# A change to a kernel

A Trainium2 kernel in Tile. Each change is traced through the code before it is run; then its result is given, and at the end why.

## The inputs

From the reference program:

~~~python
D_MODEL = 1024
BATCH = 1
SEQ = 1024
DEPTH = 2
N_META = 16
BLOCK = 128
PAD = BLOCK - N_META
MLA_HEADS = 8
MLA_NOPE = 64
MLA_ROPE = 32
MLA_QK = MLA_NOPE + MLA_ROPE
MLA_V = 64
Q_LORA = 384
KV_LORA = 256
ROPE_BASE = 10000.0
FOX_HEADS = 8
FOX_DIM = 64
CONV_WIDTH = 3
D_FF = 4 * D_MODEL
EPS = 1e-6
NEG = -1e30
N_EVEN = (DEPTH + 1) // 2
N_ODD = DEPTH // 2
ATTN_SPLITS = (Q_LORA, KV_LORA, MLA_ROPE, FOX_HEADS * FOX_DIM, FOX_HEADS * FOX_DIM, FOX_HEADS * FOX_DIM, FOX_HEADS)
ATTN_IN = Q_LORA + KV_LORA + MLA_ROPE + 3 * FOX_HEADS * FOX_DIM + FOX_HEADS
MIX_OUT = MLA_HEADS * MLA_V + FOX_HEADS * FOX_DIM
kernel_name = "hybrid_mla_fox_shortconv_trunk"
_drawn_inputs = setup_inputs
def setup_inputs(seed: int = 0) -> dict:
    key = jax.random.key(seed)
    ks = iter(jax.random.split(key, 32))
    def nrm(shape, scale):
        return jax.random.normal(next(ks), shape, jnp.float32) * scale
    def gain(shape):
        return 1.0 + 0.02 * jax.random.normal(next(ks), shape, jnp.float32)
    out_scale = (2.0 * DEPTH) ** -0.5
    return {
        "x": nrm((BATCH, SEQ, D_MODEL), 1.0),
        "meta_tokens": nrm((N_META, D_MODEL), 1.0),
        "g_mix": gain((DEPTH, D_MODEL)),
        "g_mlp": gain((DEPTH, D_MODEL)),
        "w_in_attn": nrm((N_EVEN, D_MODEL, ATTN_IN), D_MODEL ** -0.5),
        "g_cq": gain((N_EVEN, Q_LORA)),
        "w_uq": nrm((N_EVEN, Q_LORA, MLA_HEADS * MLA_QK), Q_LORA ** -0.5),
        "g_ckv": gain((N_EVEN, KV_LORA)),
        "w_ukv": nrm((N_EVEN, KV_LORA, MLA_HEADS * (MLA_NOPE + MLA_V)), KV_LORA ** -0.5),
        "g_q_mla": gain((N_EVEN, MLA_QK)),
        "g_k_mla": gain((N_EVEN, MLA_QK)),
        "g_q_fox": gain((N_EVEN, FOX_DIM)),
        "g_k_fox": gain((N_EVEN, FOX_DIM)),
        "b_forget": 2.0 + nrm((N_EVEN, FOX_HEADS), 0.1),
        "w_out_attn": nrm((N_EVEN, MIX_OUT, D_MODEL), MIX_OUT ** -0.5 * out_scale),
        "w_in_conv": nrm((N_ODD, D_MODEL, 3 * D_MODEL), D_MODEL ** -0.5),
        "conv_w": nrm((N_ODD, CONV_WIDTH, D_MODEL), CONV_WIDTH ** -0.5),
        "w_out_conv": nrm((N_ODD, D_MODEL, D_MODEL), D_MODEL ** -0.5 * out_scale),
        "w_mlp_up": nrm((DEPTH, D_MODEL, D_FF), D_MODEL ** -0.5),
        "w_mlp_down": nrm((DEPTH, D_FF, D_MODEL), D_FF ** -0.5 * out_scale),
    }
def setup_inputs(seed=0):
    import zlib
    import numpy as np
    out = dict(_drawn_inputs(seed))
    spreads = {}
    factors = {'g_mix': 3.743,
     'g_mlp': 3.4,
     'g_cq': 8.0,
     'g_ckv': 8.0,
     'g_q_mla': 8.0,
     'g_k_mla': 8.0,
     'g_q_fox': 8.0,
     'g_k_fox': 8.0,
     'b_forget': 64.0}
    for name, (base, spread) in spreads.items():
        noise = np.random.default_rng([zlib.crc32(name.encode()), seed]).standard_normal(out[name].shape)
        drawn = base * np.exp(spread * noise) if base else spread * noise
        out[name] = __import__('jax').numpy.asarray(drawn.astype(out[name].dtype))
    for name, factor in factors.items():
        out[name] = (out[name] * factor).astype(out[name].dtype)
    return out
~~~

## The kernel

This version passes the check below. Parts that the changes do not touch are left out, as marked.

~~~python
from contextlib import ExitStack
import numpy as np
import concourse.bass as bass
import concourse.tile as tile
from concourse import mybir
from concourse.masks import make_identity
from concourse._compat import with_exitstack
F32 = mybir.dt.float32
BF16 = mybir.dt.bfloat16
F32R = mybir.dt.float32r
AF = mybir.ActivationFunctionType
ALU = mybir.AluOpType
AX = mybir.AxisListType
PSUM = bass.MemoryType.PSUM
DRAM = bass.MemoryType.DRAM
P = 128
D = 1024
KD = 8
NM = 16
NT = 1040
C0 = 14
NC = NT - C0
NTT = 9
EPS = 1e-6
NEG = -1e30
BIG = 3.0e38
NQL, NKL = 384, 256
DFF = 4096
LAG = 3
ORDER = [(1, 2, 3, 4, 5, 6, 7, 8)] * 16
NS = 6
NPT = 10
FR = 28 / 56
LR = 1.3
PRE = 0
BT = 3
EV = lambda j, n: n % 3 == 0
TT = [(P * i, P) for i in range(8)] + [(1024, 16)]
def _split(n, most):
    parts = -(-n // most)
    w = -(-n // parts)
    w += w % 2
    return [(a, min(n, a + w)) for a in range(0, n, w)]
@with_exitstack
def trunk(ctx: ExitStack, tc: tile.TileContext, a: dict, out: bass.AP):
    nc = tc.nc
    V, S, G, T = nc.vector, nc.scalar, nc.gpsimd, nc.tensor
    def mm(ps, l, r, first, last):
        T.matmul(ps, lhsT=l, rhs=r, start=first, stop=last)
    def f(t):
        return t.bitcast(F32)
    def f32r(t):
        return t.bitcast(F32R)
    const = ctx.enter_context(tc.tile_pool(name="const", bufs=1))
    small = ctx.enter_context(tc.tile_pool(name="small", bufs=3))
    S.preload_act_table_set("natural_log_exp_and_others")
    ident = const.tile([P, P], F32, name="ident")
    make_identity(nc, ident)
    ones = const.tile([P, P], F32, name="ones")
    G.memset(ones, 1.0)
    gain = const.tile([P, 4, KD], F32, name="gain")
    nc.sync.dma_start(out=gain, in_=a["gain"])
    def rsqrt(out, var, n, scale, shape, tag, pool=small, w=None):
        e = V
        v = pool.tile(shape, F32, name="rs" + tag + "v")[:n]
        v = v if w is None else v[:, :w]
        e.tensor_scalar(out=v, in0=var, scalar1=scale, scalar2=EPS, op0=ALU.mult, op1=ALU.add)
        y = pool.tile(shape, F32, name="rs" + tag + "y")[:n]
        y = y if w is None else y[:, :w]
        S.activation(out=y, in_=v, func=AF.Ln)
        S.activation(out=y, in_=y, func=AF.Exp, scale=-0.5)
        t = pool.tile(shape, F32, name="rs" + tag + "t")[:n]
        t = t if w is None else t[:, :w]
        e.tensor_tensor(out=t, in0=y, in1=y, op=ALU.mult)
        e.tensor_tensor(out=t, in0=t, in1=v, op=ALU.mult)
        e.tensor_scalar(out=t, in0=t, scalar1=-0.5, scalar2=1.5, op0=ALU.mult, op1=ALU.add)
        e.tensor_tensor(out=out, in0=y, in1=t, op=ALU.mult)
    outs = ExitStack()
    with ExitStack() as att:
        ac = att.enter_context(tc.tile_pool(name="ac", bufs=1, side="right"))
        r = ac.tile([P, NTT], F32, name="r")
        kpe = ac.tile([P, NTT, 32], F32, name="kpe")
        sspe = ac.tile([P, NTT], F32, name="sspe")
        lat = ac.tile([P, 2, NTT], F32, name="lat")
        G.memset(lat, 1.0)
        lf = ac.tile([P, NTT, 8], F32, name="lf")
        G.memset(lf, 0.0)
        G.memset(kpe, 0.0)
        F0 = ac.tile([16, 8], F32, name="F0")
        Fq = ac.tile([P, 8, 8], F32, name="Fq")
        dr = ctx.enter_context(tc.tile_pool(name="dr", bufs=1, space=DRAM))
        frow_d = dr.tile([8, NT], F32, name="frow_d")
        c_d = dr.tile([NT, NQL + NKL], F32, name="c_d")
        mix_d = [dr.tile([P, NC], F32, name=f"mix_d{p}") for p in range(8)]
        fop_d = [dr.tile([8, P, NT], F32, name=f"fop_d{w}") for w in range(2)]
        qk_d = [dr.tile([8, P, NTT, 96], F32, name=f"qk_d{w}") for w in range(2)]
        v_d = [dr.tile([4, P, NTT, P], F32, name=f"v_d{w}") for w in range(2)]
        h_d = [dr.tile([P, NC], F32, name=f"h_d{m}") for m in range(KD)]
        op = att.enter_context(tc.tile_pool(name="op", bufs=8, side="right", reuse_waits="tile"))
        psum = att.enter_context(tc.tile_pool(name="psA", bufs=1, space=PSUM))
        banks = {"sc": 3, "tr": 3, "pq": 1, "av": 1}
        def bank(tag):
            return psum.tile([P, 512], F32, name=tag, bufs=banks[tag])
        with ExitStack() as s1:
            hg = s1.enter_context(tc.tile_pool(name="hg", bufs=1, side="right"))
            wst = s1.enter_context(tc.tile_pool(name="wst", bufs=4, side="right"))
            wsp = s1.enter_context(tc.tile_pool(name="wsp", bufs=11, side="right"))
            jk = s1.enter_context(tc.tile_pool(name="jk", bufs=2, side="right"))
            def weight(name, N, k):
                raw = wst.tile([P, 512], F32, name="wraw")[:, :N]
                nc.sync.dma_start(out=raw, in_=a[name][:, k, :])
                h = wsp.tile([P, 512], F32R, name="wH")[:, :N]
                l = wsp.tile([P, 512], F32R, name="wL")[:, :N]
                V.tensor_copy(out=h, in_=raw)
                G.tensor_tensor(out=l, in0=raw, in1=f(h), op=ALU.subtract)
                return h, l
            def weights(name, N):
                w = [weight(name, N, k) for k in range(KD)]
                return [x[0] for x in w], [x[1] for x in w]
            xs = ExitStack()
            xp = xs.enter_context(tc.tile_pool(name="xp", bufs=1))
            acc = [xp.tile([P, 9 * P], F32, name=f"acc{n}") for n in range(2)]
            for t, e in zip(acc, (G, V)):
                e.memset(t, 0.0)
            H, L, W0 = [], [], []
            part = [bank(t)[:, :296] for t in ("sc", "sc", "sc", "tr", "tr", "tr", "pq")]
            for k in range(KD):
                xk = xp.tile([P, NT], F32, name="xk", bufs=3)
                h = hg.tile([P, NT], F32R, name=f"hgH{k}")
                l = hg.tile([P, NT], F32R, name=f"hgL{k}")
                g = gain[:, 0, k:k + 1]
                cuts = (0, 256, 512, NT) if k == 0 else (0, NT)
                for n in range(len(cuts) - 1):
                    c = slice(cuts[n], cuts[n + 1])
                    nc.sync.dma_start(out=xk[:, c], in_=a["xT"][k][:, c])
                    if n == 0:
                        W0.append(weight("w_g0", 296, k))
                    S.activation(out=h[:, c], in_=xk[:, c], func=AF.Copy, scale=g)
                    V.scalar_tensor_tensor(out=l[:, c], in0=xk[:, c], scalar=g, in1=f(h)[:, c], op0=ALU.mult, op1=ALU.subtract)
                sq = xp.tile([P, NT], F32, name="xsq", bufs=2)
                S.activation(out=sq, in_=xk, func=AF.Square)
                (G, V)[k % 2].tensor_tensor(out=acc[k % 2][:, :NT], in0=acc[k % 2][:, :NT], in1=sq, op=ALU.add)
                H.append(h)
                L.append(l)
                for i in range(7):
                    for n, (x, w) in enumerate(((h, W0[k][0]), (h, W0[k][1]), (l, W0[k][0]))):
                        mm(part[i], x[:, P * i:P * i + P], w, k == 0 and n == 0, k == KD - 1 and n == 2)
            cs = ac.tile([P, NTT, 32], F32, name="cs")
            nc.scalar.dma_start(out=cs, in_=a["cossin"])
            grope = ac.tile([P, 2, 32], F32, name="grope")
            nc.scalar.dma_start(out=grope, in_=a["g_rope"].partition_broadcast(P))
            bfor = ac.tile([P, 8], F32, name="bfor")
            nc.scalar.dma_start(out=bfor, in_=a["b_forget"].partition_broadcast(P))
            gfox = ac.tile([P, 2, 64], F32, name="gfox")
            nc.scalar.dma_start(out=gfox, in_=a["g_fox"].partition_broadcast(P))
            gmla = ac.tile([P, 2], F32, name="gmla")
            V.memset(gmla, 1.0)
            nc.scalar.dma_start(out=gmla[0:64, :], in_=a["g_nope"])
            gc = ac.tile([P, 5], F32, name="gc")
# ... lines 160 to 162 left out
            for w in range(2):
                tb = ac.tile([P, NTT, 4, 16], F32, name=f"tab{w}")
                g1 = grope[:, w, 0:16].unsqueeze(1).broadcast_to([P, NTT, 16])
                g2 = grope[:, w, 16:32].unsqueeze(1).broadcast_to([P, NTT, 16])
                for n, (x0, g) in enumerate(((0, g1), (0, g2), (16, g2), (16, g1))):
                    V.tensor_tensor(out=tb[:, :, n, :], in0=cs[:, :, x0:x0 + 16], in1=g, op=ALU.mult)
                tab.append(tb)
            zmask = ac.tile([P, NT], BF16, name="zmask")
            G.memset(zmask, 0.0)
            G.affine_select(out=zmask[:, 912:], in_=zmask[:, 912:], compare_op=ALU.is_ge, fill=NEG, base=0,
                            pattern=[[-1, P]], channel_multiplier=1)
            identb = ac.tile([P, P], BF16, name="identb")
            V.tensor_copy(out=identb, in_=ident)
            maskb = zmask[:, 912:]
            tri = ac.tile([P, P], F32, name="tri")
            G.memset(tri, 1.0)
            G.affine_select(out=tri, in_=tri, compare_op=ALU.is_ge, fill=0.0, base=0, pattern=[[1, P]], channel_multiplier=-1)
            pss = bank("av")
            V.tensor_tensor(out=acc[0], in0=acc[0], in1=acc[1], op=ALU.add)
            for i in range(NTT):
# ... lines 183 to 185 left out
            r2 = small.tile([P, NTT], F32, name="r2", bufs=1)
            V.tensor_tensor(out=r2, in0=r, in1=r, op=ALU.mult)
            def project(i, WH, WL, N):
                t0, m = TT[i]
                ps = bank("sc")[:m, :N]
                n = 0
                for k in range(KD):
                    for x, w in ((H, WH), (H, WL), (L, WH)):
                        mm(ps, x[k][:, t0:t0 + m], w[k], n == 0, n == 23)
                        n += 1
                return ps
            def latent(ps, i, m, n, c0, which):
                j = jk.tile([P, 512], F32, name="jk")[:m, :n]
                S.activation(out=j, in_=ps, func=AF.Square, accum_out=lat[:m, which, i:i + 1])
                j = jk.tile([P, 512], F32, name="cr")[:m, :n]
                V.tensor_copy(out=j, in_=ps)
                nc.sync.dma_start(out=c_d[TT[i][0]:TT[i][0] + m, c0:c0 + n], in_=j)
            W = [x[0] for x in W0], [x[1] for x in W0]
            for i, (t0, m) in enumerate(TT):
                ps = part[i] if i < 7 else project(i, *W, 296)
                latent(ps[:, 0:NKL], i, m, NKL, NQL, 1)
                V.tensor_copy(out=kpe[:m, i, :], in_=ps[:, 256:288])
                V.tensor_copy(out=lf[:m, i, :], in_=ps[:, 288:296])
            V.tensor_tensor(out=kpe, in0=kpe, in1=r.unsqueeze(2).broadcast_to([P, NTT, 32]), op=ALU.mult)
            V.tensor_tensor(out=lf, in0=lf, in1=r.unsqueeze(2).broadcast_to([P, NTT, 8]), op=ALU.mult)
            V.tensor_tensor(out=lf, in0=lf, in1=bfor.unsqueeze(1).broadcast_to([P, NTT, 8]), op=ALU.add)
            fx = ExitStack()
            fp = fx.enter_context(tc.tile_pool(name="fp", bufs=1, reuse_waits="tile"))
            sh = [P, NTT, 8]
            az = fp.tile(sh, F32, name="az", bufs=1)
# ... lines 216 to 219 left out
            den = fp.tile(sh, F32, name="den", bufs=1)
# ... lines 221 to 223 left out
            s2 = fp.tile(sh, F32, name="s2", bufs=1)
# ... lines 225 to 231 left out
            j = fp.tile([P, NTT, 32], F32, name="pesq", bufs=1)
            V.tensor_tensor(out=j, in0=kpe, in1=kpe, op=ALU.mult)
            V.tensor_reduce(out=sspe, in_=j, axis=AX.X, op=ALU.add)
            kro = fp.tile([P, NTT, 32], F32, name="kro", bufs=1)
            V.tensor_tensor(out=kro, in0=kpe, in1=tab[1][:, :, 0:2, :].rearrange("p t a b -> p t (a b)"), op=ALU.mult)
            for w in range(2):
                V.tensor_tensor(out=j[:, :, 16 * w:16 * w + 16], in0=kpe[:, :, 16 - 16 * w:32 - 16 * w],
                                in1=tab[1][:, :, 2 + w, :], op=ALU.mult)
            V.tensor_tensor(out=kpe[:, :, 0:16], in0=kro[:, :, 0:16], in1=j[:, :, 0:16], op=ALU.subtract)
            V.tensor_tensor(out=kpe[:, :, 16:32], in0=kro[:, :, 16:32], in1=j[:, :, 16:32], op=ALU.add)
            W = weights("w_g1", NQL)
            for i, (t0, m) in enumerate(TT):
                ps = project(i, *W, NQL)
                latent(ps, i, m, NQL, 0, 0)
            for w, n in ((0, NQL), (1, NKL)):
                V.tensor_tensor(out=lat[:, w], in0=lat[:, w], in1=r2, op=ALU.mult)
                rsqrt(lat[:, w], lat[:, w], P, 1.0 / n, [P, NTT], "r")
                V.tensor_tensor(out=lat[:, w], in0=lat[:, w], in1=r, op=ALU.mult)
            frow = fp.tile([8, NT], F32, name="frow", bufs=1)
            pre = fp.tile([P, NTT, 8], F32, name="pre", bufs=1)
            G.memset(pre[:, 0, :], 0.0)
            for i in range(1, NTT):
                G.tensor_tensor(out=pre[:, i, :], in0=pre[:, i - 1, :], in1=lf[:, i - 1, :], op=ALU.add)
            pq = bank("av")
            for i0, i1 in ((0, 4), (4, 8), (8, 9)):
                ps = bank("tr")
                n = 0
                for i in range(i0, i1):
                    m = TT[i][1]
                    mm(ps[0:8, n:n + m], lf[:, i, :], tri[:, :m], True, False)
                    mm(ps[0:8, n:n + m], pre[:, i, :], ones[:, :m], False, True)
                    n += m
                V.tensor_copy(out=frow[:, P * i0:P * i0 + n], in_=ps[0:8, 0:n])
            T.transpose(pq[0:16, 64:72], frow[:, 0:16], ident[0:8, 0:8])
            for j_ in range(8):
                T.transpose(pq[:, 8 * j_:8 * j_ + 8], frow[:, 16 + P * j_:16 + P * j_ + P], ident[0:8, 0:8])
            V.tensor_copy(out=Fq.rearrange("p a b -> p (a b)"), in_=pq[:, 0:64])
            V.tensor_copy(out=F0, in_=pq[0:16, 64:72])
            V.tensor_scalar(out=frow, in0=frow, scalar1=-1.0, scalar2=None, op0=ALU.mult)
            nc.sync.dma_start(out=frow_d, in_=frow)
            fx.close()
            fs = s1.enter_context(tc.tile_pool(name="fs", bufs=2, reuse_waits="tile"))
            late = []
            def turn(w, t0, m, hl):
                ts = fs.tile([P, 8, P], F32, name="ts")
                for h0 in (0, 4):
                    pt = bank("tr")
                    for h in range(4):
                        T.transpose(pt[:, P * h:P * h + m], f(hl)[:, h0 + h, :], ident[:m, :m])
                    o = f32r(ts)[:, h0:h0 + 4, :m]
                    x = pt.rearrange("p (h t) -> p h t", t=P)[:, :, :m]
                    if h0:
                        V.tensor_copy(out=o, in_=x)
                    else:
                        S.copy(out=o, in_=x)
                nc.sync.dma_start(out=fop_d[w].rearrange("h p t -> p h t")[:, :, t0:t0 + m], in_=ts[:, :, :m])
            for w in range(2):
                W = weights(f"w_g{2 + w}", 512)
                for i, (t0, m) in enumerate(TT):
                    ps = project(i, *W, 512)
                    j = jk.tile([P, 512], F32, name="jk")[:m]
                    S.activation(out=j, in_=ps, func=AF.Square)
                    ss = small.tile([P, 8], F32, name="fss")[:m]
                    V.tensor_reduce(out=ss, in_=j.rearrange("p (h d) -> p h d", d=64), axis=AX.X, op=ALU.add)
                    V.tensor_scalar(out=ss, in0=ss, scalar1=r2[:m, i:i + 1], scalar2=None, op0=ALU.mult)
                    rr = small.tile([P, 8], F32, name="frr")[:m]
                    rsqrt(rr, ss, m, 1.0 / 64, [P, 8], "f")
                    V.tensor_scalar(out=rr, in0=rr, scalar1=r[:m, i:i + 1], scalar2=None, op0=ALU.mult)
                    x = jk.tile([P, 512], F32, name="cr")[:m].rearrange("p (h d) -> p h d", d=64)
                    V.tensor_tensor(out=x, in0=ps.rearrange("p (h d) -> p h d", d=64),
                                    in1=rr.unsqueeze(2).broadcast_to([m, 8, 64]), op=ALU.mult)
                    G.tensor_tensor(out=x, in0=x, in1=gfox[:m, w].unsqueeze(1).broadcast_to([m, 8, 64]), op=ALU.mult)
                    hl = fs.tile([P, 8, P], F32R, name="hl", bufs=3)[:m]
                    S.copy(out=hl[:, :, 0:64], in_=x)
                    G.tensor_tensor(out=hl[:, :, 64:128], in0=x, in1=f(hl)[:, :, 0:64], op=ALU.subtract)
                    late.append((w, t0, m, hl))
                    if len(late) > 2:
                        turn(*late.pop(0))
            W = weights("w_g4", 512)
            for i, (t0, m) in enumerate(TT):
                ps = project(i, *W, 512)
                if late:
                    turn(*late.pop(0))
                x = jk.tile([P, 512], F32, name="cr")[:m]
                S.activation(out=x, in_=ps, func=AF.Copy, scale=r[:m, i:i + 1])
                nc.scalar.dma_start(out=v_d[0].rearrange("r p i d -> p r i d")[:m, :, i], in_=x.rearrange("p (r d) -> p r d", d=P))
        tm = att.enter_context(tc.tile_pool(name="tm", bufs=2, side="right", reuse_waits="tile"))
        awork = att.enter_context(tc.tile_pool(name="awork", bufs=1, side="right", reuse_waits="tile"))
        Sb = [awork.tile([P, 9 * P], F32, name=f"Sb{n}") for n in range(NS)]
        wet = [0] * NS
        scount = [0]
        S0 = awork.tile([16, 16, 16], F32, name="S0")
        bias0 = awork.tile([16, 8, 16], F32, name="bias0")
        MS = 96.0 ** -0.5
        hq, vt = {}, {}
        def operand():
            return op.tile([P, NT], F32, name="op")
        def tokens(t, src):
            nc.sync.dma_start(out=t[:, 0:8], in_=src[:, 0:8])
            nc.sync.dma_start(out=t[0:16, 8], in_=src[0:16, 8])
        def values_load(h):
            if h % 2 == 0:
                vt[h // 2] = tm.tile([P, NTT, P], F32, name="v")
                tokens(vt[h // 2], v_d[1 - h // 8][h % 8 // 2])
        def first_scores(h, bias0, scale):
            ps = bank("sc")
            pp = hq[h][0]
            for x, (Q, K) in enumerate(pp):
                mm(ps[:, :256], Q[:, 0:P], K[:, 0:256], x == 0, x == len(pp) - 1)
            V.scalar_tensor_tensor(out=S0[:, h, :], in0=ps[0:16, 0:16], scalar=scale, in1=bias0, op0=ALU.mult, op1=ALU.add)
        def fox_prep(h):
            Q, K1, K2, nf = [operand() for _ in range(4)]
            w = h % 8
            nc.sync.dma_start(out=Q, in_=fop_d[0][w])
            nc.sync.dma_start(out=K1, in_=fop_d[1][w])
            nc.sync.dma_start(out=K2[0:64], in_=fop_d[1][w, 64:128])
            nc.sync.dma_start(out=K2[64:128], in_=fop_d[1][w, 0:64])
            nc.sync.dma_start(out=nf, in_=frow_d[w].partition_broadcast(P))
            Q, K1, K2 = f32r(Q), f32r(K1), f32r(K2)
            hq[h] = [(Q, K1), (Q, K2)], nf
# ... lines 352 to 357 left out
        def mla_prep(h):
# ... lines 359 to 361 left out
            for w in range(2):
                x.append(tm.tile([P, NTT, 96], F32, name=f"tm{w}"))
                tokens(x[w], qk_d[w][h])
            yield
            for w in range(2):
                h_, l_ = [f32r(operand()) for _ in range(2)]
                for i0, i1 in ((0, 4), (4, 8), (8, 9)):
                    ps = bank("tr")
                    for i in range(i0, i1):
                        m = TT[i][1]
                        T.transpose(ps[:96, P * (i - i0):P * (i - i0) + m], x[w][:m, i], ident[:m, :m])
                    n = sum(TT[i][1] for i in range(i0, i1))
                    c = slice(P * i0, P * i0 + n)
                    S.activation(out=h_[:96, c], in_=ps[:96, :n], func=AF.Copy, scale=gmla[:96, w:w + 1])
                    V.scalar_tensor_tensor(out=l_[:96, c], in0=ps[:96, :n], scalar=gmla[:96, w:w + 1], in1=f(h_)[:96, c],
                                           op0=ALU.mult, op1=ALU.subtract)
                    yield
                ops += [h_[:96], l_[:96]]
# ... lines 380 to 382 left out
        def softmax(h, j):
# ... lines 384 to 393 left out
            mx = small.tile([P, 4], F32, name="mx", bufs=6)
            n = 0
            for c0, c1 in _split(nk, 512):
                ps = bank("sc")
                w = max(c1 - c0, 256)
                dg = fox and c1 > q0
# ... lines 400 to 410 left out
            if fox:
                t = Fq[:, j - 1, h - 8:h - 7]
                nm = small.tile([P, 1], F32, name="nm", bufs=6)
                V.tensor_scalar(out=nm, in0=mx[:, n - 1:n], scalar1=t, scalar2=t, op0=ALU.subtract, op1=ALU.add)
            ls = small.tile([P, 1], F32, name="ls", bufs=6)
            S.activation(out=sb[:, :nk], in_=sb[:, :nk], func=AF.Exp, bias=nm, scale=-1.0, accum_out=ls)
# ... lines 417 to 420 left out
        def transposes(h, j, sb):
# ... lines 422 to 424 left out
            if j == base + 1:
                pts[h] = [[awork.tile([P, BT, 256], F32, name="pt", bufs=NPT) for _ in range(-(-(hv[1] + 1) // BT))]
                          for hv in halves]
            pt, jj = pts[h][x], halves[x].index(j)
            for b0 in range(0, j + 1, BT):
                b1 = min(j + 1, b0 + BT)
                ps = bank("tr")
                for b in range(b0, b1):
                    T.transpose(ps[:, P * (b - b0):P * (b - b0) + P], sb[:, P * b:P * b + P], ident)
                o = pt[b0 // BT][:, :b1 - b0, P * jj:P * jj + P]
                i = ps[:, :P * (b1 - b0)].rearrange("p (b q) -> p b q", q=P)
                if EV(j, b0 // BT):
                    V.tensor_copy(out=o, in_=i)
                else:
                    S.copy(out=o, in_=i)
            if j == base + 4:
                values(h, halves, pts.pop(h))
        def values(h, halves, pt):
            av = bank("av")
            v = vt[h // 2]
            plans = [[(i, P, 0, 256) for i in range(ja)] + [(i, P, 128, 256) for i in range(ja, jb)]
# ... lines 446 to 452 left out
            o = awork.tile([P, 256], F32, name="mixo", bufs=3)
            S.copy(out=o, in_=av[:, 0:256])
            dst = mix_d[h // 2][64 * (h % 2):64 * (h % 2) + 64]
            c = 2 + P * (halves[0][0] - 1)
# ... lines 457 to 459 left out
        def first_attend(h0):
            s0 = S0[:, h0:h0 + 8, :]
            v0 = awork.tile([16, 4, P], F32, name="v0")
            nc.sync.dma_start(out=v0, in_=v_d[1 - h0 // 8].rearrange("r p i d -> p r i d")[0:16, :, 0])
            mx0 = small.tile([16, 8], F32, name="mx0", bufs=1)
            V.tensor_reduce(out=mx0, in_=s0, axis=AX.X, op=ALU.max)
            V.tensor_tensor(out=s0, in0=s0, in1=mx0.unsqueeze(2).broadcast_to([16, 8, 16]), op=ALU.subtract)
            S.activation(out=s0, in_=s0, func=AF.Exp)
            V.tensor_reduce(out=mx0, in_=s0, axis=AX.X, op=ALU.add)
            V.reciprocal(out=mx0, in_=mx0)
            V.tensor_tensor(out=s0, in0=s0, in1=mx0.unsqueeze(2).broadcast_to([16, 8, 16]), op=ALU.mult)
            ps = bank("tr")
            for h in range(8):
                T.transpose(ps[0:16, 16 * h:16 * h + 16], s0[:, h, :], ident[:16, :16])
            pt0 = awork.tile([16, 8, 16], F32, name="pt0")
            V.tensor_copy(out=pt0.rearrange("p a b -> p (a b)"), in_=ps[0:16, 0:128])
            av = bank("av")
            for h in range(8):
                x = h % 2
                mm(av[64 * x:64 * x + 64, 2 * (h // 2):2 * (h // 2) + 2], v0[:, h // 2, 64 * x:64 * x + 64],
                   pt0[:, h, 14:16], True, True)
            o = awork.tile([P, 8], F32, name="mix0", bufs=1)
# ... lines 482 to 484 left out
        lat2 = ac.tile([P, 2, NTT], F32, name="lat2")
        spe = ac.tile([P, 2, NTT], F32, name="spe")
        V.tensor_tensor(out=lat2, in0=lat, in1=lat, op=ALU.mult)
        V.tensor_scalar(out=lat2, in0=lat2, scalar1=1.0 / 96, scalar2=None, op0=ALU.mult)
        V.memset(spe, EPS)
        V.tensor_scalar(out=spe[:, 1], in0=sspe, scalar1=1.0 / 96, scalar2=EPS, op0=ALU.mult, op1=ALU.add)
        def latent_heads():
            with ExitStack() as st:
                mw = st.enter_context(tc.tile_pool(name="mw", bufs=2, reuse_waits="tile"))
                for which, (k0, K, d) in enumerate(((0, 3, 96), (3, 2, 64))):
                    n4 = (4 * 96, 512)[which]
                    WH = mw.tile([P, 2304], F32R, name="mwH", bufs=1)[:, :2 * K * n4].rearrange("p (k n) -> p k n", k=K)
                    WL = mw.tile([P, 2304], F32R, name="mwL", bufs=1)[:, :2 * K * n4].rearrange("p (k n) -> p k n", k=K)
                    for k in range(K):
                        raw = mw.tile([P, 1024], F32, name="mraw")[:, :2 * n4]
                        nc.sync.dma_start(out=raw, in_=a[("w_uq", "w_ukv")[which]][k])
                        g = gc[:, k0 + k:k0 + k + 1]
                        S.activation(out=WH[:, k], in_=raw, func=AF.Copy, scale=g)
                        V.scalar_tensor_tensor(out=WL[:, k], in0=raw, scalar=g, in1=f(WH)[:, k], op0=ALU.mult, op1=ALU.subtract)
                        yield
                    cs_ = [None] * (NTT + 1)
                    def turn(i):
                        t0, m = TT[i]
                        cn = mw.tile([P, NQL], F32, name="cn")[:m, :P * K]
                        nc.sync.dma_start(out=cn, in_=c_d[t0:t0 + m, P * k0:P * (k0 + K)])
                        ps = bank("tr")
                        for k in range(K):
                            T.transpose(ps[:, P * k:P * k + m], cn[:, P * k:P * k + P], ident[:m, :m])
                        cH = mw.tile([P, 3, P], F32R, name="cH")[:, :K, :m]
                        cL = mw.tile([P, 3, P], F32R, name="cL")[:, :K, :m]
                        x = ps.rearrange("p (k t) -> p k t", t=P)[:, :K, :m]
                        S.copy(out=cH, in_=x)
                        V.tensor_tensor(out=cL, in0=x, in1=f(cH), op=ALU.subtract)
                        cs_[i] = cH, cL
                    turn(0)
                    for i, (t0, m) in enumerate(TT):
                        if i + 1 < NTT:
                            turn(i + 1)
                            yield
                        cH, cL = cs_[i]
                        qk = mw.tile([P, 8, 96], F32, name="qk")[:m]
                        ss = small.tile([P, 8], F32, name="mss")[:m]
                        if which:
                            vv = mw.tile([P, 512], F32, name="vv")[:m]
                        for quad in range(2):
                            ps = bank("pq")[:m, :n4]
                            n = 0
                            for k in range(K):
                                for x, w in ((cH, WH), (cH, WL), (cL, WH)):
                                    mm(ps, x[:, k], w[:, k, quad * n4:quad * n4 + n4], n == 0, n == 3 * K - 1)
                                    n += 1
                            hs = slice(4 * quad, 4 * quad + 4)
                            x = ps[:, :4 * d].rearrange("p (h d) -> p h d", d=d)
                            j = mw.tile([P, NQL], F32, name="mjk")[:m, :4 * d].rearrange("p (h d) -> p h d", d=d)
                            S.activation(out=j, in_=x, func=AF.Square)
                            S.copy(out=qk[:, hs, :d], in_=x)
                            if which:
                                S.activation(out=vv[:, 256 * quad:256 * quad + 256], in_=ps[:, 256:512], func=AF.Copy,
                                             scale=lat[:m, 1, i:i + 1])
                            V.tensor_reduce(out=ss[:, hs], in_=j, axis=AX.X, op=ALU.add)
                            yield
                        V.tensor_scalar(out=ss, in0=ss, scalar1=lat2[:m, which, i:i + 1], scalar2=spe[:m, which, i:i + 1],
                                        op0=ALU.mult, op1=ALU.add)
                        y, t, rr = [small.tile([P, 8], F32, name="m" + n)[:m] for n in "ytr"]
# ... lines 549 to 552 left out
                        V.tensor_scalar(out=t, in0=t, scalar1=-0.5, scalar2=1.5, op0=ALU.mult, op1=ALU.add)
                        V.scalar_tensor_tensor(out=rr, in0=y, scalar=lat[:m, which, i:i + 1], in1=t, op0=ALU.mult, op1=ALU.mult)
                        G.tensor_tensor(out=qk[:, :, :d], in0=qk[:, :, :d], in1=rr.unsqueeze(2).broadcast_to([m, 8, d]), op=ALU.mult)
                        if which:
                            V.tensor_tensor(out=rr, in0=y, in1=t, op=ALU.mult)
                            G.tensor_tensor(out=qk[:, :, 64:96], in0=kpe[:m, i, :].unsqueeze(1).broadcast_to([m, 8, 32]),
# ... lines 559 to 561 left out
                        else:
                            x1, x2 = qk[:, :, 64:80], qk[:, :, 80:96]
                            tb = [tab[0][:m, i, n, :].unsqueeze(1).broadcast_to([m, 8, 16]) for n in range(4)]
                            t1 = mw.tile([P, 8, 16], F32, name="t1")[:m]
                            t2 = mw.tile([P, 8, 16], F32, name="t2")[:m]
# ... lines 567 to 569 left out
                            G.tensor_tensor(out=x2, in0=x2, in1=tb[1], op=ALU.mult)
                            G.tensor_tensor(out=x1, in0=x1, in1=t1, op=ALU.subtract)
                            G.tensor_tensor(out=x2, in0=x2, in1=t2, op=ALU.add)
                        nc.scalar.dma_start(out=qk_d[which].rearrange("h p i d -> p h i d")[:m, :, i], in_=qk)
                        yield
        ALL = [(0, 342), (342, 684), (684, 1026)]
        op_ = None
        def mix(p, c0, c1):
            if c0 == 0:
                mixes[p] = [op_.tile([P, NC], F32R, name=n, bufs=4) for n in ("mixH", "mixL")]
            x = op_.tile([P, NC], F32, name="mixr", bufs=2)[:, c0:c1]
            nc.sync.dma_start(out=x, in_=mix_d[p][:, c0:c1])
            h, l = [t[:, c0:c1] for t in mixes[p]]
            S.copy(out=h, in_=x)
            G.tensor_tensor(out=l, in0=x, in1=f(h), op=ALU.subtract)
        mixes = {}
        def w_out(m, half):
            raw = op_.tile([P, 4, P], F32, name="woraw", bufs=2)
            nc.sync.dma_start(out=raw, in_=a["w_out_attn"][m, half])
            h = op_.tile([P, 4, P], F32R, name="woH", bufs=4)
            l = op_.tile([P, 4, P], F32R, name="woL", bufs=4)
            V.tensor_copy(out=h, in_=raw)
            (G if half else V).tensor_tensor(out=l, in0=raw, in1=f(h), op=ALU.subtract)
            return h, l
        def half_out(ps, w, half, c0, c1, ks=range(4)):
            for k in ks:
                H, L = mixes[4 * half + k]
                for n, (x, y) in enumerate(((H, w[0]), (L, w[0]), (H, w[1]))):
                    mm(ps, y[:, k, :], x[:, c0:c1], k == 0 and n == 0, k == 3 and n == 2)
        def partial(m, ps, src, c0, c1):
            x = op_.tile([P, 342], F32, name="hf", bufs=8)
            nc.sync.dma_start(out=x, in_=src)
            V.tensor_tensor(out=x, in0=x, in1=ps, op=ALU.add)
            nc.scalar.dma_start(out=h_d[m][:, c0:c1], in_=x)
        def fox_out():
# ... lines 605 to 607 left out
            for m in range(KD):
                w = w_out(m, 1)
                for c0, c1 in ALL:
                    ps = bank("pq")[:, :342]
                    half_out(ps, w, 1, c0, c1)
                    partial(m, ps, a["xT"][m][:, C0 + c0:C0 + c1], c0, c1)
# ... lines 614 to 619 left out
        def prep(h):
            return fox_prep(h) if h >= 8 else mla_prep(h)
# ... lines 622 to 627 left out
        for n, h in enumerate(heads):
            if n == 7:
                for _ in fill:
                    pass
                op_ = outs.enter_context(tc.tile_pool(name="outp", bufs=1, reuse_waits="tile"))
# ... lines 633 to 635 left out
            for j in ORDER[n]:
                for half in range(2):
                    if half == 0:
                        pend.append((h, j, softmax(h, j)))
                    elif len(pend) > LAG:
                        transposes(*pend.pop(0))
                        next(nxt, None)
                    credit += rate / 2
# ... lines 644 to 656 left out
        for m in range(KD):
            x = op_.tile([P, 342], F32, name="hf", bufs=8)
            nc.scalar.dma_start(out=x, in_=h_d[m][:, 0:342])
            first.append(x)
        for m in range(KD):
            w = w_out(m, 0)
            ps = bank(("sc", "pq", "sc", "sc")[m % 4])[:, :342]
            half_out(ps, w, 0, 0, 342)
            V.tensor_tensor(out=first[m], in0=first[m], in1=ps, op=ALU.add)
        mix(3, 514, NC)
    res = ctx.enter_context(tc.tile_pool(name="res", bufs=1, side="right", reuse_waits="tile"))
    mp = ctx.enter_context(tc.tile_pool(name="mp", bufs=8, space=PSUM))
    hn = ctx.enter_context(tc.tile_pool(name="hn", bufs=1, side="right", reuse_waits="tile"))
    hT = [res.tile([P, NC], F32, name=f"hT{k}") for k in range(KD)]
    REAL = [(2, 514), (514, 1026)]
    FOUR = [(2, 258), (258, 514), (514, 770), (770, 1026)]
    def wload(src):
        raw = wp.tile([P, KD, P], F32, name="raw", bufs=2)
        nc.sync.dma_start(out=raw, in_=src.rearrange("p (a b) -> p a b", b=P))
        h = wp.tile([P, KD, P], F32R, name="wH")
        l = wp.tile([P, KD, P], F32R, name="wL")
        V.tensor_copy(out=h, in_=raw)
        G.tensor_tensor(out=l, in0=raw, in1=f(h), op=ALU.subtract)
        return h, l
    def down(acts, wts, chunks, last=None, pool=None):
        def one(m, c0, c1):
            ps = mp.tile([P, 512], F32, name="mp")[:, :c1 - c0]
            n, most = 0, 3 * len(acts)
            for (xH, xL), (wH, wL) in zip(acts, wts):
                for x, w in ((xH, wH), (xL, wH), (xH, wL)):
                    mm(ps, w[:, m, :], x[:, c0:c1], n == 0, n == most - 1)
                    n += 1
            V.tensor_tensor(out=hT[m][:, c0:c1], in0=hT[m][:, c0:c1], in1=ps, op=ALU.add)
# ... lines 690 to 702 left out
    def follow(gi):
        H = [hn.tile([P, NC], F32R, name=f"nH{k}") for k in range(KD)]
        L = [hn.tile([P, NC], F32R, name=f"nL{k}") for k in range(KD)]
        R = hn.tile([P, NC], F32, name="R")
        nx.update(H=H, L=L, R=R)
        sums = {}
        def one(pool, m, c0, c1):
# ... lines 710 to 712 left out
            V.scalar_tensor_tensor(out=L[m][:, c0:c1], in0=x, scalar=g, in1=f(H[m])[:, c0:c1],
                                   op0=ALU.mult, op1=ALU.subtract)
            if m == 0:
                sums[c0] = hn.tile([P, 342], F32, name="sums", bufs=3)[:, :c1 - c0]
                S.activation(out=sums[c0], in_=x, func=AF.Square)
            else:
                sq = pool.tile([P, 512], F32, name="q")[:, :c1 - c0]
                S.activation(out=sq, in_=x, func=AF.Square)
                G.tensor_tensor(out=sums[c0], in0=sums[c0], in1=sq, op=ALU.add)
        def scale(c0, c1):
            w = c1 - c0
            ps = mp.tile([P, 512], F32, name="mp")[:, :w]
            mm(ps, ones, sums.pop(c0), True, True)
            rsqrt(R[:, c0:c1], ps, P, 1.0 / D, [P, 342], "n", hn, w)
        return one, scale
    one, scale = follow(1)
    dq = outs.enter_context(tc.tile_pool(name="dq", bufs=2, reuse_waits="tile"))
    for m in range(KD):
        nc.scalar.dma_start(out=hT[m][:, 342:], in_=h_d[m][:, 342:])
    for m in range(KD):
        S.copy(out=hT[m][:, 0:342], in_=first[m])
        one(dq, m, *ALL[0])
    for m in range(KD):
        w = w_out(m, 0)
        for c0, c1 in ALL[1:]:
            ps = mp.tile([P, 512], F32, name="mp")[:, :342]
# ... lines 739 to 745 left out
    wp = ctx.enter_context(tc.tile_pool(name="wp", bufs=5, reuse_waits="tile"))
    if "h0" in a:
        for p in range(8):
            nc.sync.dma_start(out=a["h0"][p], in_=hT[p])
    def up(H, L, w, c0, c1):
        ps = mp.tile([P, 512], F32, name="mp")[:, :c1 - c0]
        n = 0
        for k in range(KD):
            for x, y in ((H, w[0]), (L, w[0]), (H, w[1])):
                mm(ps, y[:, k, :], x[k][:, c0:c1], n == 0, n == 23)
                n += 1
        return ps
    def layer(gi, dchunks, lchunks, count, act, rows, last, rest):
        H, L, R = nx["H"], nx["L"], nx["R"]
        with ExitStack() as st:
            pool = st.enter_context(tc.tile_pool(name="act", bufs=4))
            tmp = st.enter_context(tc.tile_pool(name="atmp", bufs=4 if gi % 2 else 2))
            pend = None
            for c in range(count // 2 + 1):
                cur = []
                if c < count // 2:
                    cur.append(act(H, L, R, pool, tmp, 2 * c, rest if c == 0 else None))
                if pend is not None:
                    wts = [wload(rows[2 * c - 2]), wload(rows[2 * c - 1])]
# ... lines 770 to 773 left out
                if c < count // 2:
                    cur.append(act(H, L, R, pool, tmp, 2 * c + 1, None))
                pend = cur
    def mlp(i, chunks, lchunks, last, rest):
        def act(H, L, R, pool, tmp, m, rest):
            w = wload(a[f"w_up{i}"][m])
            aH = pool.tile([P, NC], F32R, name="aH")
            aL = pool.tile([P, NC], F32R, name="aL")
            for c0, c1 in chunks:
# ... lines 783 to 785 left out
                q = tmp.tile([P, 512], F32, name="q")[:, :c1 - c0]
                V.scalar_tensor_tensor(out=q, in0=ps, scalar=0.0, in1=R[:, c0:c1], op0=ALU.max, op1=ALU.mult)
                S.activation(out=q, in_=q, func=AF.Square)
                S.copy(out=aH[:, c0:c1], in_=q)
                (V if m == DFF // P - 1 else G).tensor_tensor(out=aL[:, c0:c1], in0=q, in1=f(aH)[:, c0:c1], op=ALU.subtract)
            return aH, aL
# ... lines 792 to 796 left out
    cw = const.tile([P, KD, 3], F32, name="cw")
    nc.scalar.dma_start(out=cw, in_=a["conv_w"])
    def conv(H, L, R, pool, tmp, m, rest):
        aH = pool.tile([P, NC], F32R, name="aH")
        aL = pool.tile([P, NC], F32R, name="aL")
        g = tmp.tile([P, NC], F32, name="cg", bufs=1)
        b = tmp.tile([P, NC], F32, name="cb", bufs=1)
# ... lines 804 to 806 left out
        for c0, c1 in ALL:
            t = tmp.tile([P, 342], F32, name="ct")
# ... lines 809 to 815 left out
        for c0, c1 in REAL:
            y = tmp.tile([P, 512], F32, name="q")
# ... lines 818 to 829 left out
    def nothing(*_):
        pass
    def store(_, m, c0, c1):
        nc.scalar.dma_start(out=out[m, :, c0 - 2:c1 - 2], in_=hT[m][:, c0:c1])
# ... lines 834 to 836 left out
    def blocks(w):
        return w.reshape(-1, P, w.shape[1]).transpose(1, 0, 2)
    def tiles(w):
        return w.reshape(KD, P, -1, P).transpose(2, 1, 0, 3).reshape(-1, P, D)
# ... lines 841 to 867 left out
def kernel(**inputs):
    import concourse.bacc as bacc
    from concourse.bass_utils import run_bass_kernel_spmd
    arrays = layouts(**{n: np.asarray(v) for n, v in inputs.items()})
    nc = bacc.Bacc("TRN2", target_bir_lowering=False, num_devices=1)
    aps = {n: nc.dram_tensor(n, v.shape, mybir.dt.from_np(v.dtype), kind="ExternalInput").ap() for n, v in arrays.items()}
    out = nc.dram_tensor("out_0_dram", (KD, P, 1024), F32, kind="ExternalOutput").ap()
    with tile.TileContext(nc, schedule_with_timeline_sim=True) as tc:
        trunk(tc, aps, out)
    r = run_bass_kernel_spmd(nc, [arrays], core_ids=[0])
    return np.ascontiguousarray(np.asarray(r.results[0]["out_0_dram"]).reshape(D, 1024).T)[None]
~~~

## The check

Each version is built for the chip and then run in the instruction-level simulator with its race detector on. The run must end, and the outputs must be finite and agree with the reference within bounds. A version can fail by a data race, a semaphore race, a deadlock, NaN or inf, wrong values, a read of memory that it has not written, or a refusal by the build. The simulator fills memory that was never written with NaN and refuses most reads of bytes that still belong to an earlier tile. Tile gives a tile its slot at its first write; tiles of one tag take their slots in the order in which the code first writes them, while other ready work may be reordered; a deadlock over slots is found when the kernel is built. The race detector takes semaphore waits and drains, with what follows from them, as order. Queue order serves between TensorE's matmuls and transposes, except in the row-tile case below; on another engine it does not order a compute instruction's write after an earlier compute instruction's read, whatever the distance. It also counts as data races, when nothing orders them, two engines on one PSUM bank and 32-partition quadrant, reads included; two matmuls from different row tiles of one tiling mode into one bank and quadrant; and two Pool instructions in which different Q7 cores both read or both write the same 16 partitions, the cores being counted from each operand's start partition. A wait on an engine's compute instruction covers its earlier compute instructions. Most reads of SBUF or PSUM bytes last written under another tensor's name are refused, padding included.

## Change 1, to the kernel above

~~~diff
--- before.py
+++ after.py
@@ -90,7 +90,7 @@
         Fq = ac.tile([P, 8, 8], F32, name="Fq")
         dr = ctx.enter_context(tc.tile_pool(name="dr", bufs=1, space=DRAM))
         frow_d = dr.tile([8, NT], F32, name="frow_d")
-        c_d = dr.tile([NT, NQL + NKL], F32, name="c_d")
+        c_d = [dr.tile([5, P, NT], F32, name=f"c_d{n}") for n in "HL"]
         mix_d = [dr.tile([P, NC], F32, name=f"mix_d{p}") for p in range(8)]
         fop_d = [dr.tile([8, P, NT], F32, name=f"fop_d{w}") for w in range(2)]
         qk_d = [dr.tile([8, P, NTT, 96], F32, name=f"qk_d{w}") for w in range(2)]
@@ -123,7 +123,7 @@
             for t, e in zip(acc, (G, V)):
                 e.memset(t, 0.0)
             H, L, W0 = [], [], []
-            part = [bank(t)[:, :296] for t in ("sc", "sc", "sc", "tr", "tr", "tr", "pq")]
+            part = [bank(t)[:, :296] for t in ("tr", "tr", "tr", "sc", "sc", "sc", "pq")]
             for k in range(KD):
                 xk = xp.tile([P, NT], F32, name="xk", bufs=3)
                 h = hg.tile([P, NT], F32R, name=f"hgH{k}")
@@ -194,16 +194,30 @@
                         mm(ps, x[k][:, t0:t0 + m], w[k], n == 0, n == 23)
                         n += 1
                 return ps
-            def latent(ps, i, m, n, c0, which):
+            def latent(ps, i, m, n, which):
                 j = jk.tile([P, 512], F32, name="jk")[:m, :n]
                 S.activation(out=j, in_=ps, func=AF.Square, accum_out=lat[:m, which, i:i + 1])
-                j = jk.tile([P, 512], F32, name="cr")[:m, :n]
+                j = jk.tile([P, 512], F32, name="cr", bufs=2)[:m, :n]
                 V.tensor_copy(out=j, in_=ps)
-                nc.sync.dma_start(out=c_d[TT[i][0]:TT[i][0] + m, c0:c0 + n], in_=j)
+                late.append((i, m, j, n // P, 3 * which))
+            def turn_latent(i, m, j, K, k0):
+                ps = bank("tr")
+                for k in range(K):
+                    T.transpose(ps[:, P * k:P * k + m], j[:, P * k:P * k + P], ident[:m, :m])
+                x = ps.rearrange("p (k t) -> p k t", t=P)[:, :K, :m]
+                h, l = [jk.tile([P, 3, P], F32, name=n)[:, :K, :m] for n in ("lh", "ll")]
+                S.copy(out=f32r(h), in_=x)
+                V.tensor_tensor(out=f32r(l), in0=x, in1=h, op=ALU.subtract)
+                t0 = TT[i][0]
+                for d, t in zip(c_d, (h, l)):
+                    nc.sync.dma_start(out=d[k0:k0 + K].rearrange("k p t -> p k t")[:, :, t0:t0 + m], in_=t)
+            late = []
             W = [x[0] for x in W0], [x[1] for x in W0]
             for i, (t0, m) in enumerate(TT):
                 ps = part[i] if i < 7 else project(i, *W, 296)
-                latent(ps[:, 0:NKL], i, m, NKL, NQL, 1)
+                if i > 1:
+                    turn_latent(*late.pop(0))
+                latent(ps[:, 0:NKL], i, m, NKL, 1)
                 V.tensor_copy(out=kpe[:m, i, :], in_=ps[:, 256:288])
                 V.tensor_copy(out=lf[:m, i, :], in_=ps[:, 288:296])
             V.tensor_tensor(out=kpe, in0=kpe, in1=r.unsqueeze(2).broadcast_to([P, NTT, 32]), op=ALU.mult)
@@ -242,7 +256,8 @@
             W = weights("w_g1", NQL)
             for i, (t0, m) in enumerate(TT):
                 ps = project(i, *W, NQL)
-                latent(ps, i, m, NQL, 0, 0)
+                turn_latent(*late.pop(0))
+                latent(ps, i, m, NQL, 0)
             for w, n in ((0, NQL), (1, NKL)):
                 V.tensor_tensor(out=lat[:, w], in0=lat[:, w], in1=r2, op=ALU.mult)
                 rsqrt(lat[:, w], lat[:, w], P, 1.0 / n, [P, NTT], "r")
@@ -271,6 +286,8 @@
             nc.sync.dma_start(out=frow_d, in_=frow)
             fx.close()
             fs = s1.enter_context(tc.tile_pool(name="fs", bufs=2, reuse_waits="tile"))
+            for x in late:
+                turn_latent(*x)
             late = []
             def turn(w, t0, m, hl):
                 ts = fs.tile([P, 8, P], F32, name="ts")
@@ -297,7 +314,7 @@
                     rr = small.tile([P, 8], F32, name="frr")[:m]
                     rsqrt(rr, ss, m, 1.0 / 64, [P, 8], "f")
                     V.tensor_scalar(out=rr, in0=rr, scalar1=r[:m, i:i + 1], scalar2=None, op0=ALU.mult)
-                    x = jk.tile([P, 512], F32, name="cr")[:m].rearrange("p (h d) -> p h d", d=64)
+                    x = jk.tile([P, 512], F32, name="cr", bufs=2)[:m].rearrange("p (h d) -> p h d", d=64)
                     V.tensor_tensor(out=x, in0=ps.rearrange("p (h d) -> p h d", d=64),
                                     in1=rr.unsqueeze(2).broadcast_to([m, 8, 64]), op=ALU.mult)
                     G.tensor_tensor(out=x, in0=x, in1=gfox[:m, w].unsqueeze(1).broadcast_to([m, 8, 64]), op=ALU.mult)
@@ -312,7 +329,7 @@
                 ps = project(i, *W, 512)
                 if late:
                     turn(*late.pop(0))
-                x = jk.tile([P, 512], F32, name="cr")[:m]
+                x = jk.tile([P, 512], F32, name="cr", bufs=2)[:m]
                 S.activation(out=x, in_=ps, func=AF.Copy, scale=r[:m, i:i + 1])
                 nc.scalar.dma_start(out=v_d[0].rearrange("r p i d -> p r i d")[:m, :, i], in_=x.rearrange("p (r d) -> p r d", d=P))
         tm = att.enter_context(tc.tile_pool(name="tm", bufs=2, side="right", reuse_waits="tile"))
@@ -505,16 +522,10 @@
                     cs_ = [None] * (NTT + 1)
                     def turn(i):
                         t0, m = TT[i]
-                        cn = mw.tile([P, NQL], F32, name="cn")[:m, :P * K]
-                        nc.sync.dma_start(out=cn, in_=c_d[t0:t0 + m, P * k0:P * (k0 + K)])
-                        ps = bank("tr")
-                        for k in range(K):
-                            T.transpose(ps[:, P * k:P * k + m], cn[:, P * k:P * k + P], ident[:m, :m])
-                        cH = mw.tile([P, 3, P], F32R, name="cH")[:, :K, :m]
-                        cL = mw.tile([P, 3, P], F32R, name="cL")[:, :K, :m]
-                        x = ps.rearrange("p (k t) -> p k t", t=P)[:, :K, :m]
-                        S.copy(out=cH, in_=x)
-                        V.tensor_tensor(out=cL, in0=x, in1=f(cH), op=ALU.subtract)
+                        cH, cL = [mw.tile([P, 3, P], F32, name=n, bufs=3)[:, :K, :m] for n in ("cH", "cL")]
+                        for d, t in zip(c_d, (cH, cL)):
+                            nc.sync.dma_start(out=t, in_=d[k0:k0 + K].rearrange("k p t -> p k t")[:, :, t0:t0 + m])
+                        cH, cL = f32r(cH), f32r(cL)
                         cs_[i] = cH, cL
                     turn(0)
                     for i, (t0, m) in enumerate(TT):
~~~

### Trace

1. The hunks, in order.
   - `c_d` changes from one DRAM tile `[NT, 640]` to two tiles `[5, P, NT]` (H and L).
   - `part` swaps tags: parts 0-2 take `tr`, 3-5 take `sc`, 6 takes `pq`.
   - `latent` loses its DMA and `c0`, and appends to `late`. The new `turn_latent` transposes in a `tr` bank, splits into tags `lh`/`ll` of `jk`, and writes both `c_d` tiles. The w_g0 loop drains one entry per trip from i = 2.
   - The w_g1 loop drains one entry per trip.
   - The remaining entries are flushed after `fs` opens, before `late = []`.
   - Two `cr` sites state `bufs=2`, which `jk` already had.
   - In `latent_heads`, `turn` drops `cn`, the `tr` bank and the split. It loads `cH`, `cL` (F32, `bufs=3`) and bitcasts them.

2. Does the tag swap starve a bank? `banks` gives sc 3, tr 3, pq 1, so seven parts are live at once, as many as the slots. At i = 2 `turn_latent` first writes a fourth `tr` tile, which needs part[0]. Its readers are the Square, the `cr` copy and the `kpe`/`lf` copies, all written at i = 0. The turn at i = 3 needs part[1], done at i = 1. The turn at i = 4 needs part[2], read at i = 2. At i = 7 `project` takes `sc` from part[3], done at i = 3; at i = 8 it takes part[4]. Every wait points backwards in code order, and the transposes come after all part matmuls on TensorE.

3. Do two `cr` slots cover the delayed reads? Trips 0 and 1 fill slots 0 and 1. At i = 2, `turn_latent(*late.pop(0))` stands before `latent(...)`, so entry 0's transposes are already written when the third `cr` tile asks for its slot. At i = 8 entry 6 is popped and 8 appended, leaving 7 and 8. In w_g1, i = 0 pops 7 and then appends; i = 1 pops 8; i = 8 leaves two. The flush reads those two before the fox loop's first `cr`. At most two are ever live, and by step 2 the waits of the turns for `tr` point backwards too, so no cycle over `cr` arises.

4. Are the tuples right? `late.append((i, m, j, n // P, 3 * which))` gives K = 2, k0 = 3 for the 256-wide latent and K = 3, k0 = 0 for the 384-wide one. The consumer loops over `((0, 3, 96), (3, 2, 64))`, the same k0 and K. An entry crossing from w_g0 to w_g1 carries its own K and k0. `late` is bound before the first call; the later `late = []` comes after the flush, and `turn` then appends only its own 4-tuples.

5. Shapes at the ends. For i = 0, `j` is `[128, 256]`, the transposes write `ps[:, 0:128]` and `ps[:, 128:256]`, and `x` is `[128, 2, 128]`. For i = 8, m = 16: the input is `j[:16, ...]` with `ident[:16, :16]`, the output is columns 128k to 128k+16 on all partitions, and `x` reads exactly those. No unwritten PSUM byte is read. A full `tr` tile is 512 fp32, one bank; K = 3 uses 384 columns.

6. Operand legality and bank conflicts. `S.copy(out=f32r(h), in_=x)` reads PSUM and writes SBUF. `V.tensor_tensor(out=f32r(l), in0=x, in1=h)` has one PSUM input, which the Trainium skill's PSUM page allows. ScalarE and VectorE read the same bank, but VectorE also needs `h`, a tracked dependency that orders the two. The next transposes into that slot wait for its release. Both DMAs start on `nc.sync` and move F32 to F32, so they need no cast.

7. Are the DRAM bytes written before they are read? The union over i of `t0:t0+m` is 0 to 1040, for k 3-4 from w_g0 and for k 0-2 from w_g1, in both tiles. The reads in `latent_heads` use the same tile objects and the same slices `d[k0:k0+K]... [:, :, t0:t0+m]`. Tile tracks these accesses, so a load waits for the store's completion, which the skill's DMA page asks for. That the same queue issues both is not relied on.

8. Are the values preserved? H is the f32r rounding of the raw projection and L is `x - h` rounded to f32r, the arithmetic of the removed lines. The DMA copies bits. `cH, cL = f32r(cH), f32r(cL)` then gives the matmul f32r operands whose bits were already rounded; `fop_d` to `operand()` follows the same route for fox. The per-token scaling stays in `lat`/`lat2`, which the diff leaves alone.

9. Slots in `latent_heads`. `turn(0)` is followed by `turn(i + 1)` before trip i's matmuls, so two `cH` tiles are live, against three slots. At i = 2, `turn(3)` needs the slot of tile 0, read at trip 0. When `which` becomes 1 the same tags hold K = 2 slices, again after earlier readers. Removing the `tr` bank there only frees pressure.

10. Space. `mw` loses `cn` (2 × 1536) and two-slot `cH`/`cL` (6144), 9216 bytes, and gains 2 × 3 × 1536 = 9216: unchanged. `jk` gains 2 × 2 × 1536 = 6144. With `xp` open, the right side, padded to 32 bytes, is ac 11616 + op 33280 + hg 66560 + wst 8192 + wsp 45056 + jk 14336 = 179040. On the left, const is 1248, xp is 9216 + 12480 + 8320 = 30016, and visible `small` is about 2112, together 33376. The total is 212416. The SBUF page gives 224 KiB minus 16 KiB, 212992, and calls it approximate. It fits by about 400 bytes, with any `small` tiles in left-out lines uncounted.

11. After `xp` closes, `fs` is 8192 + 12288 = 20480, well below 30016, so that stage is looser. Whether the hidden lines 183 to 185 or softmax add a `small` tag cannot be told. The three-tag `rsqrt` set for `[P, 9]` costs 576 and is already counted once under tag "r".

12. Remaining order. The flush after `fx.close()` uses `jk` and `tr`, both still open, and precedes `turn`. `lh`/`ll` have two slots, released by their stores, which wait on nothing later. GpSimd gains no instruction, so no Q7 overlap is new.

13. Forecast. No fault in order, slots, indices or values follows from the printed lines. The riskiest new access is the delayed read of `cr` in `turn_latent`, closed by the pop standing before `latent` in both loops together with the backward `tr` waits of step 2. The remaining risk is the tight SBUF sum, which would show as a build refusal. A pass is the likelier outcome.

Verdict before the run: it passes the check (chance of passing: 77 in 100).

### Result

The version passed the check.

## Why change 1 passed

A near version deadlocked:

~~~text
DeadlockException: Deadlock detected!
Tile cr_518 (needed by I-519, InstTensorCopy from kernel.py::201) is waiting for a slot of tag 'cr' (without tag= or offset=, a tile's tag is its name) of pool 'jk' (bufs=2); all of that tag's slots are held by cr_497, cr_503.
Tile tr_507 (needed by I-508, InstMatmult from kernel.py::206) is waiting for a slot of tag 'tr' (without tag= or offset=, a tile's tag is its name) of pool 'psA' (bufs=3); all of that tag's slots are held by tr_139, tr_140, tr_141.
[cut]
~~~

From that version to this one:

~~~diff
--- before.py
+++ after.py
@@ -124,5 +124,5 @@
                 e.memset(t, 0.0)
             H, L, W0 = [], [], []
-            part = [bank(t)[:, :296] for t in ("sc", "sc", "sc", "tr", "tr", "tr", "pq")]
+            part = [bank(t)[:, :296] for t in ("tr", "tr", "tr", "sc", "sc", "sc", "pq")]
             for k in range(KD):
                 xk = xp.tile([P, NT], F32, name="xk", bufs=3)
~~~

The easiest place to break is the new `turn_latent`, called from i = 2 in the w_g0 loop. It needs a `tr` bank while the seven `part` banks are still draining in order i = 0 to 6.

The line `part = [... ("tr", "tr", "tr", "sc", "sc", "sc", "pq")]` puts the `tr` banks first. Their readers stand at i = 0, 1 and 2; the first three turns, at i = 2, 3 and 4, take those banks in that order. At i = 7 and 8 `project` takes `sc` banks last read at i = 3 and 4.

The near version gave `tr` to parts 3, 4 and 5, which match `tr_139, tr_140, tr_141`. The turn's `tr_507` then waits for part 3's readers at i = 3, among them that trip's `cr` copy. That `cr` tile comes after `cr_518` in its tag. `cr_518` waits for a slot held by `cr_497` and `cr_503`; the first is freed only by the transposes into `tr_507`. The cycle closes.

The rule is from the task's statement of Tile: tiles of one tag are first written in code order. The message shows the held slots. The deadlock is found at build, so no program exists.

On a chip. No chip run of this version is shown, and a pass in the simulator leaves that open.

The trace in hindsight. The forecast was right, and step 2 decided it, with step 3 supplying the `cr` half: part[0] to part[2] are read at i = 0, 1 and 2, and the pop stands before `latent`.

False: step 1, "Two `cr` sites state `bufs=2`"; the diff adds it at three, the first being in `latent`. False too: step 4, "`turn` then appends only its own 4-tuples"; `turn` appends nothing, and it is the fox loop's `late.append((w, t0, m, hl))` that adds the 4-tuples `turn` takes.

The SBUF sum of step 10 recounts to 212416, about 400 under about 212,800. The pass settles that doubt, and step 11's doubt about unseen `small` tiles, which rested on left-out lines.

To carry over. When a change makes a loop take a bank from a tag whose slots still hold results drained in order by that loop, check trip by trip that the slot it needs had its last reader in an earlier trip, or at least that this reader does not need a second tag which that trip's new work must first release.
